# A change to a kernel

A Trainium2 kernel in raw Bass. Each change is traced through the code before it is run; then its result is given, and at the end why.

## The inputs

From the reference program:

~~~python
D_MODEL = 1024
BATCH = 1
SEQ = 512
DEPTH = 1
DEC_BATCH = 8
DEC_SEQ = 8
PAST_LEN = 2048
PAGE_SIZE = 128
N_HEADS = 8
HEAD_DIM = 64
N_KV_HEADS = 2
Q_PER_KV = N_HEADS // N_KV_HEADS
ATTN_WIDTH = N_HEADS * HEAD_DIM
CMP_BLOCK = 64
TOP_K_BLOCKS = 16
WINDOW = 512
WIN_QBLK = 128
SLC_QBLK = 32
FORCE_SCORE = 1.0e4
POOL_WIDTH = D_MODEL - ATTN_WIDTH
POOL_WINDOWS = (2, 4, 8, 16)
N_POOL_GROUPS = len(POOL_WINDOWS)
POOL_GROUP_WIDTH = POOL_WIDTH // N_POOL_GROUPS
POOL_BUF = max(POOL_WINDOWS) - 1
KV_COLS = 2 * N_KV_HEADS * HEAD_DIM
GATE_COLS = 3 * N_HEADS
IN_COLS = ATTN_WIDTH + 3 * KV_COLS + GATE_COLS + POOL_WIDTH
N_EXPERT_GROUPS = 4
EXPERTS_PER_GROUP = 4
N_EXPERTS = N_EXPERT_GROUPS * EXPERTS_PER_GROUP
D_EXPERT = 512
TOP_K_EXPERTS = 2
EPS = 1e-6
NEG = -1e30
kernel_name = 'hymba_nsa_pool_hmoe_step'
~~~

The reference program's inputs, by name, type and shape:

~~~text
x_prompt: float32 [1, 512, 1024]
x_sample: float32 [8, 8, 1024]
cache_cmp_kv: float32 [160, 128, 2, 2, 64]
cache_slc_kv: float32 [160, 128, 2, 2, 64]
state_win_kv: float32 [8, 512, 2, 2, 64]
state_pool: float32 [8, 15, 512]
page_table: int32 [8, 16]
norm1_g: float32 [1024]
w_in: float32 [1024, 1816]
q_norm_g: float32 [64]
k_norm_cmp_g: float32 [64]
k_norm_slc_g: float32 [64]
k_norm_win_g: float32 [64]
cmp_pos_emb: float32 [64, 64]
w_cmp_k: float32 [64, 64, 64]
w_cmp_v: float32 [64, 64, 64]
pool_w: float32 [4, 128, 128]
pool_scale: float32 [512]
w_out: float32 [1024, 1024]
norm2_g: float32 [1024]
w_router_group: float32 [1024, 4]
w_router_expert: float32 [1024, 16]
w_gate: float32 [16, 1024, 512]
w_up: float32 [16, 1024, 512]
w_down: float32 [16, 512, 1024]
~~~

## The kernel

This version passes the check below. Parts that the changes do not touch are left out, as marked.

~~~python
from contextlib import ExitStack
import concourse.bass as bass
import numpy as np
from concourse import mybir
F32 = mybir.dt.float32
I32 = mybir.dt.int32
ACT = mybir.ActivationFunctionType
ALU = mybir.AluOpType
X = mybir.AxisListType.X
P = 128
D = 1024
KC = D // P
SEQ, DB, DS, PAST = 512, 8, 8, 2048
NS = DB * DS
NT = SEQ + NS
TILES = 5
ROWS = [P, P, P, P, NS]
H, HD, KVH, G = 8, 64, 2, 4
PAGES = PAST // P
NPAGES = DB * PAGES
NBS = PAST // 64
NBP = SEQ // 64
COLS = 1816
WC = COLS // 4
WH = WC // 2
CCMP, CSLC, CWIN, CGATE, CU = 512, 768, 1024, 1280, 1304
WINDOWS = (2, 4, 8, 16)
NE, NG, EPG, DE = 16, 4, 4, 512
# ... lines 29 to 33 left out
EPS = 1e-6
NEG = -1e30
FINAL = (0, 1, 2, 3, 4, 7, 5)
AHEAD = 3
TINY = 1.1754943508222875e-38
# ... lines 39 to 45 stand in the diff
         ("row", P), ("tile", TILES), ("valid", TILES)]
def place(h):
    return h % G * KVH + h // G
def spread(ap, axis, n):
    shape = list(ap.shape)
# ... lines 51 to 62 stand in the diff
            each = -(-HD // count)
# ... lines 64 to 70 stand in the diff
        if bank is None:
            bank = nxt[0] % pool
            nxt[0] = bank + 1
        plan[name] = (bank, used[bank])
        used[bank] += 1
# ... lines 76 to 87 left out
    for i in range(TILES):
        add(("qT", i))
        add(("kT", i))
    add("gate_rows")
    nxt[0] = 0
# ... lines 93 to 99 stand in the diff
        for r, d in compress_steps(u):
            if d == 0:
                add(("cmp", r, 0), bank=4)
                add(("cmp", r, 1), bank=5)
        for at, names in ((AT_NORM, [("key_norm", 5)]), (AT_LOGITS, [("cmp_s", 4), ("pc_s", 5)]), (AT_SUM, [("cmp_sum", 4)]),
                          (AT_VALUES, [("vcT", 5)]), (AT_TURNED, [("pc_T", 5)])):
            if u == at:
                for name, b in names:
                    add(name, bank=b)
# ... lines 109 to 117 stand in the diff
            for c in range(5):
                if c < 4:
                    for s in range(2):
                        add(("slc_k", t, c, s))
                if c:
# ... lines 123 to 155 left out
def hybrid_step(nc, a, out, scratch):
    with ExitStack() as ctx:
        def sb(name, shape, dt=F32):
            return ctx.enter_context(nc.sbuf_tensor(name, shape, dt))
        def sem(name):
            return ctx.enter_context(nc.semaphore(name))
        def sems(name, n):
            return [sem(f"{name}{i}") for i in range(n)]
        bank = [ctx.enter_context(nc.psum_tensor(f"bank{i}", [P, 512], F32)) for i in range(8)]
# ... lines 165 to 167 left out
        def ps(name):
            return bank[plan[name][0]]
        def opened(pe, name):
            b, n = plan[name]
            if n:
                pe.wait_ge(free[b], n)
        def filled(eng, name):
            b, n = plan[name]
            eng.wait_ge(full[b], n + 1)
        def taken(eng, name):
            b, n = plan[name]
            eng.wait_ge(free[b], n + 1)
        def written(ins, name):
            ins.then_inc(full[plan[name][0]], 1)
        def read(ins, name):
            ins.then_inc(free[plan[name][0]], 1)
        arena = sb("arena", [P, 2 * KC * WC + 2 * SLOTS * P])
        proj = sb("proj", [P, TILES, COLS])
        xh = sb("xh", [P, TILES, D])
        amT = sb("amT", [P, KC, NT])
        qT = sb("qT", [P, G, SEQ + 0])
        qTs = sb("qTs", [P, G, NS])
        QB = sb("QB", [P, DB, P])
# ... lines 191 to 193 left out
        VC = sb("VC", [P, 3, P])
        mats = sb("mats", [P, 5, P])
        slc_bias = sb("slc_bias", [P, PAST])
# ... lines 197 to 204 left out
        st = sb("st", [P, 96])
        posc = sb("posc", [P, 2])
        kpb = sb("kpb", [P, KVH * NBP])
        ident, ones, upper, gsum, eones = (mats[:, i, :] for i in range(5))
# ... lines 209 to 212 left out
        def view(t, o, *shape):
            n = int(np.prod(shape))
            v = t[:, o:o + n]
            if len(shape) == 2:
                v = v.rearrange("p (a b) -> p a b", b=shape[1])
            if len(shape) == 3:
                v = v.rearrange("p (a b c) -> p a b c", b=shape[1], c=shape[2])
            return v
# ... lines 221 to 238 left out
        posr = VC[:, 0, 0:HD]
        kcr, vcr, ktmp = (view(xflat, 4160 + i * 2 * 132, 2 * 132) for i in range(3))
        cache = view(arena, 2 * KC * WC, SLOTS, 2 * P)
        def keys_of(kv, rows, slots, d):
            return cache.rearrange("p n (c h d) -> p n c h d", c=2, h=KVH)[rows, 0:slots, kv, :, d]
        SLC = 2 * 4096
# ... lines 245 to 250 stand in the diff
        ec = view(xflat, 4160, PAIRS, NBS)
        score = view(xflat, 4288, PAIRS, NBS + 1)
        pw = proj[:, 0, 0:512].rearrange("p (a b) -> p a b", b=P)
        cT = proj[:, 1, 0:512].rearrange("p (a b) -> p a b", b=P)
        co = proj[:, 2, 0:512]
        pcz = view(pflat, 4 * COLS, 4, H * NBP)
        pcm = view(pflat, 4 * COLS + 256, 4, H * NBP)
        Vblk = view(xflat, 4430, 512)
        SW, WW = PAST + NS, 512 + NS
        S = [view(arena, i * SW, SW) for i in range(2)]
# ... lines 261 to 320 left out
        ld_c3 = sem("slc_bias_loaded")
# ... lines 322 to 324 left out
        ld_cache = sem("cmp_pages_loaded")
        ld_dist = sem("dist_loaded")
        ld_pages = sems("slc_pages_loaded", 4)
        ld_values = sems("slc_values_loaded", 4)
# ... lines 329 to 346 left out
        ld_last = sem("last_cmp_pages_loaded")
# ... lines 348 to 350 left out
        extra = sem("cache_extras_ready")
# ... lines 352 to 354 left out
        kct_ready = sem("kc_transposed_ready")
        vct_ready = sem("vc_transposed_ready")
        cz = sem("cmp_logits_ready")
        ce = sem("cmp_exp_ready")
        cp = sem("cmp_p_ready")
        pcp = sem("pc_p_ready")
# ... lines 361 to 367 stand in the diff
        s_e = sem("slc_exp_ready")
        w_z = sem("win_logits_ready")
        w_e = sem("win_exp_ready")
        diag_ready = sem("diag_ready")
        qb_ready = sem("qb_ready")
# ... lines 373 to 380 left out
        qb_clear = sem("qb_cleared")
        z_clear = sem("small_areas_cleared")
# ... lines 383 to 436 left out
        def _(sp):
            def load_x(i, signal):
                src = a["x_prompt"][0, i * P:(i + 1) * P, :] if i < 4 else a["x_sample"].rearrange("b q d -> (b q) d")
                sp.dma_start(xh[0:ROWS[i], i, :], src).then_inc(signal, 16)
                if i == 4 and signal is ld_x[4]:
                    sp.dma_start(xh[NS:P, i, :], src).then_inc(signal, 16)
# ... lines 443 to 445 left out
            def load_win(c, k0=0, k1=KC, signal=None):
                src = a["w_in"].rearrange("(k p) c -> p k c", p=P)[:, k0:k1, c * WC:(c + 1) * WC]
                sp.dma_start(w_in[c % 2][:, k0:k1, :], src).then_inc(signal or ld_win[c % 2], 16)
# ... lines 449 to 454 left out
            for j, name in enumerate(("q_norm_g", "k_norm_slc_g", "k_norm_win_g")):
                sp.dma_start(gains[:, j, :], spread(a[name].rearrange("(a n) -> a n", a=1), 0, P)).then_inc(ld_c1, 16)
            for par in range(2):
                sp.dma_start(cols[64 * par:64 * par + 64, 0:1], a["k_norm_cmp_g"].rearrange("(n a) -> n a", a=1)).then_inc(ld_c1, 16)
# ... lines 459 to 464 left out
            sp.dma_start(slc_bias[:, :], a["c_bands"]).then_inc(ld_c2, 16)
            sp.dma_start(pool_w, a["pool_w"].rearrange("g c e -> c g e")).then_inc(ld_c2, 16)
            sp.dma_start(statep[0:120, :], a["state_pool"].rearrange("b r c -> (b r) c")).then_inc(ld_c2, 16)
            table_rows = a["page_table"]
            regs = [sp.alloc_register(f"page{k}") for k in range(PAGES)]
# ... lines 470 to 474 left out
            def load_cache(r, first, count):
                def one(b, k, page):
                    src = a["cache_cmp_kv"][bass.ds(page, 1), :, :, :, :].rearrange("a p c h d -> (a p) (c h d)")
                    dst = cache[:, bass.ds(b * PAGES + k - r * 64, 1), :].rearrange("p a c -> p (a c)")
                    sp.dma_start(dst, src).then_inc(ld_cache, 16)
                load_pages(4 * r + first, count, one)
            def load_wcmp(which):
                w = a["w_cmp_k"] if which == 0 else a["w_cmp_v"]
                for par in range(2):
                    sp.dma_start(w_cmp[which][64 * par:64 * par + 64, :, :], w).then_inc(ld_wcmp, 16)
# ... lines 485 to 492 left out
            for par in range(2):
                sp.dma_start(posr[64 * par:64 * par + 64, :], a["cmp_pos_emb"]).then_inc(ld_pos, 16)
# ... lines 495 to 500 left out
            def store(dst, src, signal=st_out):
                sp.dma_start(dst, src).then_inc(signal, 16)
# ... lines 503 to 514 left out
            store(kvp("new_slc_kv_prompt"), proj[:, 0:4, CSLC:CSLC + 256])
            store(kvs("new_slc_kv_sample"), proj[0:NS, 4, CSLC:CSLC + 256])
            store(kvp("new_win_kv_prompt"), proj[:, 0:4, CWIN:CWIN + 256])
            for b in range(DB):
# ... lines 519 to 525 stand in the diff
                    page = sp.snap(regs[k], min_val=0, max_val=a["cache_slc_kv"].shape[0] - 1)
                    src = a["cache_slc_kv"][bass.ds(page, 1), :, first:first + count, :, :].rearrange("a p c h d -> (a p) (c h d)")
                    sp.dma_start(pages[b % 4][:, k, first * P:(first + count) * P], src)\
                        .then_inc((ld_values if first else ld_pages)[b % 4], 16)
            def load_wst(b):
                if b >= 4:
                    filled(sp, ("win_o", b // 2 - 2))
                    sp.wait_ge(st_win[b % 4], 32)
                src = a["state_win_kv"][b].rearrange("(n p) c h d -> p n (c h d)", p=P)
                sp.dma_start(wst[b % 4], src).then_inc(ld_win_state[b % 4], 16)
# ... lines 536 to 561 stand in the diff
                    r0 = (h2 * G + g) * HD
                    sp.dma_start(w_out[64 * h2:64 * h2 + 64, g, :], a["w_out"][r0:r0 + HD, :]).then_inc(ld_wout, 16)
            sp.dma_start(w_out[:, 4:8, :], a["w_out"][512:1024, :].rearrange("(k p) c -> p k c", p=P)).then_inc(ld_wout, 16)
            for t in (2, 3):
# ... lines 566 to 570 left out
            sp.dma_start(g2b, spread(a["norm2_g"].rearrange("(a n) -> a n", a=1), 0, P)).then_inc(ld_g2, 16)
            def load_matrix(e, j, slot):
                if j < 2:
                    w = (a["w_gate"], a["w_up"])[j]
                    dst = wslot[slot].rearrange("p (k f) -> p k f", k=KC)
                    src = w[bass.ds(e, 1), :, :].rearrange("a (k p) f -> p (a k) f", p=P)
                else:
                    dst = wslot[slot].rearrange("p (k f) -> p k f", k=DE // P)
                    src = a["w_down"][bass.ds(e, 1), :, :].rearrange("a (k p) f -> p (a k) f", p=P)
                sp.dma_start(dst, src).then_inc(ld_w[slot], 16)
            load_matrix(0, 0, 2)
            load_matrix(0, 1, 3)
            sp.wait_ge(a_ready, PAIRS)
# ... lines 584 to 592 left out
            with sp.If(crowded(sp)):
                sp.wait_ge(product, 3 * NE)
                sp.wait_ge(early_added, 1)
                with sp.Fori(0, NE) as e:
                    sp.wait_ge(o_p, e * MORE)
                    for j in range(3):
                        if j < 2:
                            dst = wslot[j].rearrange("p (k f) -> p k f", k=KC)
                            src = (a["w_gate"], a["w_up"])[j][bass.ds(e, 1), :, :].rearrange("a (k p) f -> p (a k) f", p=P)
                        else:
                            dst = wslot[j].rearrange("p (k f) -> p k f", k=DE // P)
                            src = a["w_down"][bass.ds(e, 1), :, :].rearrange("a (k p) f -> p (a k) f", p=P)
                        sp.dma_start(dst, src).then_inc(o_w, 16)
            for n in range(2 * TILES):
                i, c = n % TILES, slice(n // TILES * 512, (n // TILES + 1) * 512)
                sp.wait_ge(y_ready, n + 1)
                dst = out["y_prompt"][0, i * P:(i + 1) * P, c] if i < 4 else out["y_sample"].rearrange("b q d -> (b q) d")[:, c]
                sp.dma_start(dst, xh[0:ROWS[i], i, c]).then_inc(st_res, 16)
            sp.wait_ge(st_res, 32 * TILES)
        @block.tensor
        def _(pe):
# ... lines 614 to 651 left out
            for g in range(4):
# ... lines 653 to 666 left out
                taken(pe, ("pool_s", g))
                opened(pe, ("mix_p", g))
                written(pe.matmul(ps(("mix_p", g))[:, :], pool_w[:, g, :], dT[:, 0:SEQ], start=True, stop=True), ("mix_p", g))
                opened(pe, ("mix_s", g))
# ... lines 671 to 679 stand in the diff
                        opened(pe, ("cmp", r, par))
                slots = 65 if r == 0 else SLOTS
                for par in range(2):
                    rows = slice(64 * par, 64 * par + 64)
                    for kv in range(2):
                        last = pe.matmul(ps(("cmp", r, par))[64 * kv:64 * kv + 64, 0:2 * slots], w_cmp[kv][rows, d, :],
                                         keys_of(kv, rows, slots, d), start=d == 0, stop=d == HD - 1)
# ... lines 687 to 694 left out
                    last = pe.transpose(ps(("qT", i))[:, j * P:j * P + n], proj[0:n, i, j * P:(j + 1) * P], ident[0:n, 0:n])
# ... lines 696 to 706 left out
            def beside(u):
# ... lines 708 to 711 left out
                if u == AT_LOGITS:
                    pe.wait_ge(kct_ready, 6)
                    pe.wait_ge(qb_ready, 16)
# ... lines 715 to 735 left out
                        last = pe.transpose(ps("vcT")[0:n, j * P:(j + 1) * P], vct[:, j * P:j * P + n], ident)
# ... lines 737 to 743 left out
            def cmp_values():
# ... lines 745 to 749 left out
                pe.wait_ge(vb, 16 * H)
# ... lines 751 to 760 left out
            pairs = prompt_pairs()
            def p_scores(u):
# ... lines 763 to 765 left out
                for k in range(KVH):
                    rows = slice(64 * k, 64 * k + 64)
                    opened(pe, ("p_s", u, k))
                    written(pe.matmul(ps(("p_s", u, k))[:, 0:n], qT[rows, g, i * P:(i + 1) * P], kt[rows, 0:n], start=True, stop=True),
                            ("p_s", u, k))
            def p_values(v):
# ... lines 772 to 792 stand in the diff
                    compress(r, d)
                beside(u)
# ... lines 795 to 806 stand in the diff
                    if c < 4:
                        for s in range(2):
                            b = 2 * t + s
                            if c == 0:
                                pe.wait_ge(ld_pages[b % 4], 16 * PAGES * (b // 4 + 1))
# ... lines 812 to 853 left out
            def s_values(t):
                for b in (2 * t, 2 * t + 1):
                    if b >= 4:
                        pe.wait_ge(ld_values[b % 4], 16 * PAGES)
# ... lines 858 to 882 left out
                for s in range(2):
                    o = ps(name)[:, 64 * s:64 * s + 64]
                    for k in range(PAGES):
                        c0 = (k % 4) * P + 64 * s
# ... lines 887 to 894 left out
                for s in range(2):
                    o = ps(name)[:, 64 * s:64 * s + 64]
                    for k in range(4):
                        c0 = k * P + 64 * s
# ... lines 899 to 939 left out
            def router_logits(i):
                n = ROWS[i]
                for half in range(2):
                    taken(pe, ("nT", i, half))
                opened(pe, ("logit", i))
                for k in range(KC):
                    last = pe.matmul(ps(("logit", i))[0:n, 0:NG + NE], n2T[:, k, 0:n], w_r[:, k, :], start=k == 0, stop=k == KC - 1)
# ... lines 947 to 955 stand in the diff
                    projected(i, 0)
                if i == 4:
                    projected_sample()
                if i:
# ... lines 960 to 1074 left out
        def _(sc):
# ... lines 1076 to 1079 left out
            for i in range(TILES):
# ... lines 1081 to 1083 left out
                sc.activation(view(pflat, 0, D), xh[:, i, :], ACT.Square, accum_out=st[:, i:i + 1]).then_inc(act_sq, 1)
            sc.wait_ge(ms_ready, 1)
            sc.activation(st[:, 16:21], st[:, 8:13], ACT.Sqrt).then_inc(rt_ready, 1)
            sc.wait_ge(rstd_ready, 1)
            for c in range(4):
                for i in range(TILES):
                    n = ROWS[i]
                    if (c * TILES + i) % 2 == 0:
                        filled(sc, ("in", c, i))
                        for q in range(2 if i == 4 else 0):
                            r = slice(NS * q, NS * q + NS)
                            last = sc.activation(proj[0:NS, 4, c * WC + q * WH:c * WC + (q + 1) * WH], ps(("in", c, 4))[r, 0:WH], ACT.Copy,
                                                 scale=rstd[r, 0, 4:5])
                        if i < 4:
                            last = sc.activation(proj[0:n, i, c * WC:(c + 1) * WC], ps(("in", c, i))[0:n, 0:WC], ACT.Copy,
                                                 scale=rstd[0:n, 0, i:i + 1])
                        read(last, ("in", c, i))
                if c == 2:
# ... lines 1102 to 1104 left out
                    sc.activation(qsq, proj[:, :, 0:512], ACT.Square).then_inc(heads_sq, 1)
                    sc.activation(ksq[:, :, 0:P], proj[:, :, CSLC:CSLC + P], ACT.Square).then_inc(heads_sq, 1)
                    sc.activation(ksq[:, :, P:2 * P], proj[:, :, CWIN:CWIN + P], ACT.Square).then_inc(heads_sq, 1)
                    sc.wait_ge(heads_ms, 1)
                    sc.activation(nrm[:, :, :], nrm[:, :, :], ACT.Sqrt).then_inc(heads_rt, 1)
                    sc.activation(gate[:, :, :], proj[:, :, CGATE:CGATE + 24], ACT.Exp, scale=-1.0).then_inc(g_exp, 1)
            for g in range(4):
# ... lines 1112 to 1116 left out
                read(sc.activation(amT[:, 4 + g, 0:SEQ], ps(("mix_p", g))[:, :], ACT.Copy, scale=cols[:, 1 + g:2 + g]), ("mix_p", g))
            for i in range(TILES):
                n = ROWS[i]
                dst = qT[:, :, i * P:(i + 1) * P] if i < 4 else qTs[:, :, :]
                read(copy4(("qT", i), dst, n), ("qT", i))
# ... lines 1122 to 1135 stand in the diff
                    sc.wait_ge(kc_ms, 1)
                    sc.activation(ktmp, ktmp, ACT.Sqrt).then_inc(kc_rt, 1)
                if u == AT_LOGITS:
                    sc.wait_ge(cz, 1)
                    sc.activation(ec, zc, ACT.Exp).then_inc(ce, 1)
                    sc.wait_ge(cz, 2)
                    sc.activation(pcm, pcz, ACT.Exp).then_inc(ce, 1)
                if u == AT_VALUES:
                    filled(sc, "vcT")
                    sc.activation(VC[:, 0:2, :], ps("vcT")[:, 0:2 * P].rearrange("p (a b) -> p a b", a=2), ACT.Copy)
                    read(sc.activation(VC[0:NBP, 2, :], ps("vcT")[0:NBP, 2 * P:3 * P], ACT.Copy), "vcT")
                if u == AT_TURNED:
                    filled(sc, "pc_T")
                    read(sc.activation(pcT[0:64, :, :], ps("pc_T")[0:64, :].rearrange("p (i t) -> p i t", t=P), ACT.Copy), "pc_T")
                if u < NP:
                    i, g, b = pairs[u]
                    if u == 2:
                        sc.wait_ge(st_pool, 16 * (1 + DB))
# ... lines 1154 to 1163 stand in the diff
                        kb_free(sc, t, 2 * c)
                        filled(sc, ("slc_k", t, c, 0))
                        read(sc.activation(kb[(10 * t + 2 * c) % 4], ps(("slc_k", t, c, 0))[:, :], ACT.Copy), ("slc_k", t, c, 0))
                    kb_free(sc, t, 8)
                    filled(sc, ("win_k", t, 0))
# ... lines 1169 to 1171 left out
                    sc.activation(S[t % 2], S[t % 2], ACT.Exp, bias=st[:, 80:81], scale=-1.0, accum_out=st[:, d:d + 1]).then_inc(s_e, 1)
                    sc.wait_ge(w_z, t + 1)
                    sc.activation(SN[t % 2], SN[t % 2], ACT.Exp, bias=st[:, 81:82], scale=-1.0, accum_out=st[:, d + 1:d + 2]).then_inc(w_e, 1)
# ... lines 1175 to 1195 left out
            for i in range(TILES):
                n = ROWS[i]
                if i == 4:
# ... lines 1199 to 1201 left out
                    sc.sem_inc(h_moved, 1)
# ... lines 1203 to 1205 left out
                sc.activation(view(pflat, 0, D)[0:n, :], xh[0:n, i, :], ACT.Square, accum_out=st[0:n, 8 + i:9 + i]).then_inc(h_sq, 1)
                sc.wait_ge(h_ms, i + 1)
                sc.activation(st[0:n, 16 + i:17 + i], st[0:n, 24 + i:25 + i], ACT.Sqrt).then_inc(h_rt, 1)
# ... lines 1209 to 1212 left out
            sc.activation(r1[7], r1[6], ACT.Exp).then_inc(r_exp, 1)
            BG, BU, (BX, _), BH, BY = EXPERT_BANKS
            def gathered(n):
                sc.wait_ge(xt_full, n)
                sc.activation(xgT[:, 0:4, :], BX[:, :].rearrange("p (k t) -> p k t", k=4), ACT.Copy).then_inc(xgt_ready, 1)
            def expert(it, s, last_one):
# ... lines 1219 to 1225 left out
                for half in range(2):
                    sc.wait_ge((down_half, product)[half], (e + 1, e * 3 + 3)[half])
                    sc.activation(ytok[:, half * 512:(half + 1) * 512], BY[half][:, :], ACT.Copy).then_inc(y_taken, 1)
# ... lines 1229 to 1231 left out
                sc.dma_start(scratch["y"].rearrange("(r e) d -> r e d", e=NE - 1)[0:P, bass.ds(e, 1), :], ytok.rearrange("p (a d) -> p a d", a=1)).then_inc(st_y, 16)
# ... lines 1233 to 1239 left out
            with sc.If(more):
                with sc.Fori(0, NE) as e:
                    with sc.Fori(0, MORE) as t:
                        n = e * MORE + t
                        sc.wait_ge(o_x, n + 1)
                        sc.activation(xgT[:, 0:4, :], BX[:, :].rearrange("p (k t) -> p k t", k=4), ACT.Copy).then_inc(o_xc, 1)
# ... lines 1246 to 1252 left out
                        dst = scratch["more_y"].rearrange("(r e) d -> r e d", e=NE)[bass.ds(t * P, P), bass.ds(e, 1), :]
                        sc.dma_start(dst, more_rows.rearrange("p (a d) -> p a d", a=1)).then_inc(o_st, 16)
        @block.vector
        def _(ve):
            steps = [0]
            def link(ins):
                steps[0] += 1
                ins.then_inc(dve, 1)
                ve.wait_ge(dve, steps[0])
            def bc(ap, n):
                return spread(ap.rearrange("p (a b) -> p a b", b=1), 2, n)
            def gained(i):
                n = ROWS[i]
                for half in range(2):
                    filled(ve, ("xT", i, half))
                    src = ps(("xT", i, half))[:, :].rearrange("p (k t) -> p k t", k=4)[:, :, 0:n]
# ... lines 1269 to 1347 left out
            def gates_of(i, b):
                return gate[:, i, :].rearrange("p (k j b) -> p j k b", k=KVH, j=G)[:, :, :, b]
            def turned(src, dst, signal):
                s3 = src.rearrange("p (n h) -> p n h", h=2)
                d3 = dst.rearrange("p (n r) -> p n r", r=2)
                for h in range(2):
                    for par in range(2):
                        ve.tensor_copy(d3[64 * h:64 * h + 64, :, par], s3[64 * par:64 * par + 64, :, h]).then_inc(signal, 1)
# ... lines 1356 to 1358 left out
            def beside(u):
                if u == AT_NORM:
# ... lines 1361 to 1363 left out
                    ve.sem_inc(kc_ms, 1)
                if u == AT_KEYS:
# ... lines 1366 to 1370 left out
                    ve.wait_ge(kct_ready, 4)
                    for h in range(KVH):
                        ve.tensor_copy(kpb[64 * h:64 * h + 64, h * NBP:(h + 1) * NBP], KCT[64 * h:64 * h + 64, DB * NBS:NBALL])\
                            .then_inc(kct_ready, 1)
                    turned(vcr, vct, vct_ready)
                if u == AT_LOGITS:
# ... lines 1377 to 1381 left out
                    ve.tensor_tensor(zc, zc, bc(st[:, 0:4], NBS), ALU.subtract).then_inc(cz, 1)
# ... lines 1383 to 1407 left out
                if u == AT_SUM:
                    filled(ve, "cmp_sum")
                    ve.wait_ge(z_clear, 1)
# ... lines 1411 to 1419 left out
            pairs = prompt_pairs()
            ve.wait_ge(g_ready, 1)
            ve.wait_ge(ld_dist, 16)
            def logits_of(u):
                i, g, b = pairs[u]
                n = (i + 1) * P
                for k in range(KVH):
                    c = 32 + 2 * (u % 4) + k
                    if u >= 4:
                        filled(ve, ("p_T", u - 4, k))
# ... lines 1430 to 1451 stand in the diff
                        for par in range(2):
                            taken(ve, ("cmp", r, par))
                        if r == 1:
                            ve.tensor_tensor(ktmp, kcr, kcr, ALU.mult).then_inc(kc_sq, 1)
                beside(u)
                if u < NP:
                    i, g, b = pairs[u]
                    if u == 2:
                        ve.wait_ge(st_pool, 16 * (1 + DB))
# ... lines 1461 to 1466 stand in the diff
                    if t == 1:
                        ve.wait_ge(z_clear, 3)
                        ve.wait_ge(cp, 1)
                        for s in range(2):
                            for tp in range(2):
                                c0 = (2 * tp + s) * NBS
# ... lines 1473 to 1492 left out
                            read(ve.tensor_copy(kb[(10 * t + 2 * c + 1) % 4], ps(("slc_k", t, c, 1))[:, :]), ("slc_k", t, c, 1))
# ... lines 1494 to 1503 left out
                    ve.tensor_reduce(st[:, 80:81], st[:, 84:89], X, ALU.min).then_inc(s_z, 1)
# ... lines 1505 to 1508 left out
                    read(ve.tensor_tensor_reduce(Wb[:, 0:512], ps(("win_s", t))[:, :], table["win_bias"], -1.0, 3e38, ALU.add,
                                                 ALU.min, st[:, 90:91]), ("win_s", t))
                    filled(ve, ("neww_s", t))
                    read(ve.tensor_tensor_reduce(Wb[:, 512:WW], ps(("neww_s", t))[:, 0:NS], nb, -1.0, 3e38, ALU.add, ALU.min,
                                                 st[:, 91:92]), ("neww_s", t))
# ... lines 1514 to 1521 stand in the diff
                        taken(ve, ("pc_o", g))
                        ve.sem_inc(p_a, 1)
                if t:
                    p = t - 1
# ... lines 1526 to 1546 left out
                    read(ve.tensor_tensor(t2, ps(("slc_o", p))[:, 0:P], bcs[:, P:2 * P], ALU.mult), ("slc_o", p))
# ... lines 1548 to 1561 left out
            for i in range(TILES):
# ... lines 1563 to 1572 left out
                ve.sem_inc(h_ready, 1)
                def rows_of_router():
                    for half in range(2):
                        filled(ve, ("nT", i, half))
                        src = ps(("nT", i, half))[:, :].rearrange("p (k t) -> p k t", k=4)[:, :, 0:n]
                        read(ve.tensor_tensor(n2T[:, 4 * half:4 * half + 4, 0:n], src, bc(g2[:, 4 * half:4 * half + 4], n), ALU.mult),
                             ("nT", i, half))
                def normed_rows():
                    ve.wait_ge(h_sq, i + 1)
                    ve.tensor_scalar(st[0:n, 24 + i:25 + i], st[0:n, 8 + i:9 + i], 1.0 / D, EPS, ALU.mult, ALU.add).then_inc(h_ms, 1)
# ... lines 1583 to 1714 left out
            ve.sem_inc(early_added, 1)
# ... lines 1716 to 1733 left out
            for n in range(2 * TILES):
# ... lines 1735 to 1737 left out
                ve.tensor_tensor(x, bank[FINAL[n % 7]][0:ROWS[i], :], x, ALU.add).then_inc(y_ready, 1)
        @block.gpsimd
        def _(po):
            counts = {}
            def alone(ins, signal):
                n = counts[id(signal)] = counts.get(id(signal), 0) + 1
                ins.then_inc(signal, 1)
                po.wait_ge(signal, n)
# ... lines 1746 to 1764 left out
            po.wait_ge(ld_pos, 32)
            alone(po.tensor_copy(cache[:, 64, :].rearrange("p (a d) -> p a d", d=HD),
                                 spread(posr.rearrange("p (a d) -> p a d", a=1), 1, 4)), extra)
            for i in range(TILES):
# ... lines 1769 to 1823 stand in the diff
            for e in range(NE):
                if e >= 2:
                    po.wait_ge(xt_full, e - 1)
                po.indirect_dma_start(xg[e % 2], None, scratch["n2"], bass.IndirectOffsetOnAxis(idx[:, e:e + 1], 0))\
# ... lines 1828 to 1836 left out
            with po.If(crowded(po)):
# ... lines 1838 to 1845 left out
                with po.Fori(0, NE) as e:
                    with po.Fori(0, MORE) as t:
# ... lines 1848 to 1850 left out
                        src = scratch["tokens"].rearrange("(r e) a -> r (e a)", e=NE)[bass.ds(t * P + P, P), bass.ds(e, 1)]
                        po.dma_start(over_idx[:, :], src, allow_slow_non_contiguous=True).then_inc(o_idx, 16)
# ... lines 1853 to 1859 left out
                for i in range(TILES):
# ... lines 1861 to 1863 left out
                    for k in range(2):
                        po.indirect_dma_start(over_yb[k][0:m, :], None, scratch["more_y"],
                                              bass.IndirectOffsetOnAxis(row_i[0:m, 1, k, i:i + 1], 0)).then_inc(o_yl, 16)
# ... lines 1867 to 1869 left out
            po.wait_ge(st_pool, 16 * (1 + DB))
N_C1 = 16 * (1 + 3 + 2 + 4 + 2 + 1 + 1)
N_OUT = 3 + 3 + DB
def tables():
# ... lines 1874 to 1915 left out
    for g, w in enumerate(WINDOWS):
# ... lines 1917 to 1921 left out
        ds = tok[None, :] % 8 - tok[:, None] % 8
# ... lines 1923 to 1949 left out
def kernel(**inputs):
# ... lines 1951 to 1954 left out
    for name, value in [(n, inputs[n]) for n in _INS] + list(tables().items()):
        value = np.ascontiguousarray(value)
        arrays[f"in_{name}"] = value
        ins[name] = nc.dram_tensor(f"in_{name}", value.shape, mybir.dt.from_np(value.dtype), kind="ExternalInput").ap()
    for name, shape in _OUTS:
        outs[name] = nc.dram_tensor(f"out_{name}", shape, F32, kind="ExternalOutput").ap()
    scratch = {"n2": nc.dram_tensor("normed_rows", (NT, D), F32).ap(),
               "tokens": nc.dram_tensor("token_of_slot", (NE * CAP, 1), I32).ap(),
               "y": nc.dram_tensor("expert_rows", (EARLY, D), F32).ap(),
               "more_y": nc.dram_tensor("more_expert_rows", (NE * MORE * P, D), F32).ap()}
# ... lines 1965 to 1967 left out
~~~

## The check

Each version is built for the chip and then run in the instruction-level simulator with its race detector on. The run must end, and the outputs must be finite and agree with the reference within bounds. A version can fail by a data race, a semaphore race, a deadlock, NaN or inf, wrong values, a read of memory that it has not written, or a refusal by the build. The simulator fills memory that was never written with NaN and refuses most reads of bytes that still belong to an earlier tile.

## Change 1, to the kernel above

~~~diff
--- before.py
+++ after.py
@@ -39,7 +39,7 @@
 PAIRS = 4
 SLOTS = 68
 NBALL = NPAGES * 2 + NBP
-CMP_UNITS = [(0, 4), (18, 4)]
+CMP_UNITS = [(0, 6), (17, 4)]
 SLOPES = [2.0 ** -(h + 1) for h in range(H)]
 SMALL = [("bias_c", NBS), ("new_bias", PAIRS * NS), ("win_bias", 512), ("head", 24), ("pc_bias", 4 * H * NBP), ("slope", H), ("inv_slope", H),
          ("prio", NE), ("prio4", NG), ("expert", NE), ("token", TILES),
@@ -51,12 +51,14 @@
     shape[axis] = n
     return ap.broadcast_to(shape)
 def prompt_pairs():
-    return [(i, 2 * gp + e, b) for i in (3, 2, 1, 0) for gp in range(2) for b in range(2) for e in range(2)]
+    return [(i, 2 * gp + e, b) for i in (3, 2, 1, 0) for b in range(2) for gp in range(2) for e in range(2)]
 NP = len(prompt_pairs())
+NW = NP // 4
 def values_at(u):
     return u // 2 - 1 if u >= 2 and u % 2 == 0 else None
-def turned_out_at(u):
-    return prompt_pairs()[2 * values_at(u - 1)][0] if u % 8 == 1 and u > 1 else None
+def fourth_at(u, lead):
+    w, rest = (u - lead) // 4, (u - lead) % 4
+    return w if u >= lead and rest == 0 and w < NW else None
 def compress_steps(u):
     for r, (first, count) in enumerate(CMP_UNITS):
         if first <= u < first + count:
@@ -64,7 +66,7 @@
             return [(r, d) for d in range((u - first) * each, min(HD, (u - first + 1) * each))]
     return []
 AT_NORM, AT_KEYS, AT_LOGITS, AT_PROBS, AT_SUM, AT_MASK, AT_VALUES, AT_TURNED = \
-    23, 24, 26, 27, 28, 29, 25, 29
+    22, 23, 25, 26, 27, 28, 24, 28
 def psum_plan():
     plan, used, nxt = {}, [0] * 8, [0]
     def add(name, bank=None, pool=8):
@@ -93,7 +95,7 @@
     for u in range(AHEAD):
         for k in range(KVH):
             add(("p_s", u, k), bank=k)
-    for u in range(NP + 1):
+    for u in range(NP + 3):
         if u + AHEAD < NP:
             for k in range(KVH):
                 add(("p_s", u + AHEAD, k), bank=k)
@@ -109,9 +111,12 @@
         if u < NP:
             for k in range(KVH):
                 add(("p_T", u, k), bank=2 + k)
-        if u % 8 == 2:
-            i = prompt_pairs()[2 * values_at(u)][0]
-            add(("p_o", i), bank=6 + i % 2)
+        w = fourth_at(u, 6)
+        if w is not None:
+            add(("p_w", w), bank=6 + w % 2)
+        w = fourth_at(u, 2)
+        if w is not None:
+            add(("p_o", w), bank=6 + w % 2)
     nxt[0] = 0
     for t in range(PAIRS + 1):
         if t < PAIRS:
@@ -245,6 +250,8 @@
         pages = [view(arena, SLC + i * 4096, PAGES, 2 * P) for i in range(4)]
         pS = [view(arena, 4096 + i * 1024, KVH, 512) for i in range(3)] + [view(slc_bias, 0, KVH, 512)]
         dist = view(slc_bias, 3 * 512, 512)
+        shares = view(slc_bias, 2 * 512, 2 * G, HD)
+        second = sb("second_branch", [P, G, P])
         pT = [proj[:, 0:4, c:c + 512] for c in (0, CU)]
         vct = view(xflat, 4688, NBALL)
         zc = view(xflat, 4952, PAIRS, NBS)
@@ -361,7 +368,7 @@
         vb = sem("vblk_ready")
         p_e = sem("prompt_exp_ready")
         p_w = sem("prompt_weights_ready")
-        p_g = sem("prompt_rows_weighted")
+        p_g = sem("prompt_weights_spread")
         p_a = sem("prompt_cmp_added")
         st_pool = sem("new_pool_prompt_stored")
         s_z = sem("slc_logits_ready")
@@ -519,7 +526,12 @@
                 store(out["new_win_kv_sample"][b, 504:512].rearrange("q c h d -> q (c h d)"), proj[8 * b:8 * b + 8, 4, CWIN:CWIN + 256])
             for par in range(2):
                 filled(sp, ("cmp", 0, par))
-            load_cache(1, 0, 3)
+            for b in (4, 5):
+                sp.load(regs, table_rows[b:b + 1, :])
+                for k in range(PAGES):
+                    page = sp.snap(regs[k], min_val=0, max_val=a["cache_cmp_kv"].shape[0] - 1)
+                    src = a["cache_cmp_kv"][bass.ds(page, 1), :, :, :, :].rearrange("a p c h d -> (a p) (c h d)")
+                    sp.dma_start(cache[:, (b - 4) * PAGES + k, :], src).then_inc(ld_cache, 16)
             def load_slc(b, first, count):
                 sp.load(regs, table_rows[b:b + 1, :])
                 for k in range(PAGES):
@@ -536,26 +548,22 @@
             for par in range(2):
                 filled(sp, ("cmp", 1, par))
             load_slc(0, 0, 2)
-            load_slc(1, 0, 2)
             load_wst(0)
             load_wst(1)
-            load_slc(2, 0, 2)
-            load_slc(3, 0, 2)
-            load_wst(2)
-            load_wst(3)
             for k in range(KVH):
                 filled(sp, ("p_T", NP - 1, k))
             sp.dma_start(slc_bias[:, :], a["c_slc_bias"]).then_inc(ld_c3, 16)
+            load_slc(2, 0, 2)
+            load_wst(2)
+            load_wst(3)
             for t in range(2, PAIRS):
                 filled(sp, ("slc_k", t - 2, 3, 1))
-                for b in (2 * t, 2 * t + 1):
-                    load_slc(b, 0, 1)
+                load_slc(2 * t, 0, 1)
             for t in range(2, PAIRS):
                 filled(sp, ("slc_o", t - 2))
                 for b in (2 * t, 2 * t + 1):
                     load_wst(b)
-                for b in (2 * t, 2 * t + 1):
-                    load_slc(b, 1, 1)
+                load_slc(2 * t, 1, 1)
             filled(sp, ("slc_o", 2))
             for g in range(G):
                 for h2 in range(KVH):
@@ -671,9 +679,9 @@
                 written(pe.matmul(ps(("mix_s", g))[:, 0:NS], pool_w[:, g, :], dT[:, SEQ:NT], start=True, stop=True), ("mix_s", g))
             def compress(r, d):
                 if d == 0:
-                    pe.wait_ge(ld_cache, (r * 48 + 64) * 16)
+                    pe.wait_ge(ld_cache, (r * 32 + 64) * 16)
                     if r == 1:
-                        pe.wait_ge(ld_last, PAGES * 16)
+                        pe.wait_ge(ld_last, 2 * PAGES * 16)
                     pe.wait_ge(extra, r + 1)
                     pe.wait_ge(ld_wcmp, 64)
                     for par in range(2):
@@ -772,21 +780,28 @@
                 i, g, b = pairs[2 * v]
                 for k in range(KVH):
                     taken(pe, ("p_T", 2 * v + 1, k))
-                if g == b == 0:
-                    opened(pe, ("p_o", i))
+                if g == 0:
+                    opened(pe, ("p_o", v // 2))
                 v0 = (CSLC, CWIN)[b] + P
                 for c in range(i + 1):
                     for k in range(KVH):
-                        last = pe.matmul(ps(("p_o", i))[64 * k:64 * k + 64, g * P:(g + 2) * P], proj[:, c, v0 + 64 * k:v0 + 64 * k + 64],
-                                         pT[v % 2][:, c, k * 256:(k + 1) * 256], start=b == c == 0, stop=b == 1 and c == i)
-                if g == 2 and b == 1:
-                    written(last, ("p_o", i))
+                        last = pe.matmul(ps(("p_o", v // 2))[64 * k:64 * k + 64, g * P:(g + 2) * P],
+                                         proj[:, c, v0 + 64 * k:v0 + 64 * k + 64], pT[v % 2][:, c, k * 256:(k + 1) * 256],
+                                         start=c == 0, stop=c == i)
+                if g == 2:
+                    written(last, ("p_o", v // 2))
+            def p_shares(w):
+                pe.wait_ge(p_g, w + 1)
+                opened(pe, ("p_w", w))
+                for g in range(G):
+                    last = pe.transpose(ps(("p_w", w))[:, g * P:(g + 1) * P], shares[:, 2 * g:2 * g + 2, :].rearrange("p k d -> p (k d)"), ident)
+                written(last, ("p_w", w))
             for i in range(4):
                 taken(pe, ("qT", i))
                 taken(pe, ("kT", i))
             for u in range(AHEAD):
                 p_scores(u)
-            for u in range(NP + 1):
+            for u in range(NP + 3):
                 if u + AHEAD < NP:
                     p_scores(u + AHEAD)
                 for r, d in compress_steps(u):
@@ -795,12 +810,14 @@
                 if u < NP:
                     i, g, b = pairs[u]
                     for k in range(KVH):
-                        pe.wait_ge(p_g, 2 * u + k + 1)
+                        pe.wait_ge(p_e, 2 * u + k + 1)
                         opened(pe, ("p_T", u, k))
                         for c in range(i + 1):
                             last = pe.transpose(ps(("p_T", u, k))[:, c * P:(c + 1) * P], pS[u % 4][:, k, c * P:(c + 1) * P], ident)
                         written(last, ("p_T", u, k))
-                if values_at(u) is not None:
+                if fourth_at(u, 6) is not None:
+                    p_shares(fourth_at(u, 6))
+                if values_at(u) is not None and u <= NP:
                     p_values(values_at(u))
             def s_scores(t):
                 for c in range(5):
@@ -947,9 +964,7 @@
                 written(last, ("logit", i))
             for i in range(TILES + 1):
                 if i == 0:
-                    pe.wait_ge(p_a, G)
-                    for j in range(4):
-                        taken(pe, ("p_o", j))
+                    pe.wait_ge(p_a, NW + G)
                 if i == 4:
                     pe.wait_ge(a_ready, PAIRS)
                 if i < 4:
@@ -1122,14 +1137,16 @@
             pairs = prompt_pairs()
             def p_exp(u):
                 n = (pairs[u][0] + 1) * P
+                if u % 4 == 0 and u >= 8:
+                    sc.wait_ge(p_g, u // 4 - 1)
                 for k in range(KVH):
-                    c = 2 * (u % 4) + k
+                    m, d = 32 + 2 * (u % 4) + k, 40 + 2 * (u % 8) + k
                     taken(sc, ("p_s", u, k))
                     z = pS[u % 4][:, k, 0:n]
-                    sc.activation(z, z, ACT.Exp, bias=st[:, 32 + c:33 + c], scale=-1.0, accum_out=st[:, 40 + c:41 + c]).then_inc(p_e, 1)
+                    sc.activation(z, z, ACT.Exp, bias=st[:, m:m + 1], scale=-1.0, accum_out=st[:, d:d + 1]).then_inc(p_e, 1)
             for u in range(AHEAD):
                 p_exp(u)
-            for u in range(NP + 2):
+            for u in range(NP + 3):
                 if u + AHEAD < NP:
                     p_exp(u + AHEAD)
                 if u == AT_NORM:
@@ -1154,10 +1171,14 @@
                     filled(sc, ("p_T", u, 0))
                     src = ps(("p_T", u, 0))[:, 0:(i + 1) * P].rearrange("p (c q) -> p c q", q=P)
                     read(sc.activation(pT[u // 2 % 2][:, 0:i + 1, u % 2 * P:u % 2 * P + P], src, ACT.Copy), ("p_T", u, 0))
-                i = turned_out_at(u)
-                if i is not None:
-                    filled(sc, ("p_o", i))
-                    read(sc.activation(amT[:, 0:4, i * P:(i + 1) * P], ps(("p_o", i))[:, :].rearrange("p (g q) -> p g q", q=P), ACT.Copy), ("p_o", i))
+                w = fourth_at(u, 5)
+                if w is not None:
+                    i, g, b = pairs[4 * w]
+                    filled(sc, ("p_o", w))
+                    if b == 1 and w >= 2:
+                        sc.wait_ge(p_a, w - 1)
+                    dst = amT[:, 0:4, i * P:(i + 1) * P] if b == 0 else second[:, :, :]
+                    read(sc.activation(dst, ps(("p_o", w))[:, :].rearrange("p (g q) -> p g q", q=P), ACT.Copy), ("p_o", w))
             for t in range(PAIRS + 1):
                 if t < PAIRS:
                     for c in range(4):
@@ -1430,22 +1451,34 @@
                     filled(ve, ("p_s", u, k))
                     read(ve.tensor_tensor_reduce(pS[u % 4][:, k, 0:n], ps(("p_s", u, k))[:, 0:n], dist[:, SEQ - n:SEQ], -SLOPES[g + G * k], 3e38,
                                                  ALU.add, ALU.min, st[:, c:c + 1]), ("p_s", u, k))
-            def weights_of(u):
-                i, g, b = pairs[u]
-                c = 2 * (u % 4)
-                ve.wait_ge(p_e, 2 * u + 2)
-                link(ve.reciprocal(st[:, 48 + c:50 + c], st[:, 40 + c:42 + c]))
-                ve.tensor_tensor(st[:, 48 + c:50 + c], st[:, 48 + c:50 + c], gates_of(i, b + 1)[:, g, :], ALU.mult).then_inc(p_w, 1)
-            logits_of(0)
-            logits_of(1)
-            weights_of(0)
-            logits_of(2)
-            weights_of(1)
-            for u in range(NP + 1):
+            def weights_of(w):
+                i, g, b = pairs[4 * w]
+                d = st[:, 40 + 8 * (w % 2):48 + 8 * (w % 2)]
+                ve.wait_ge(p_e, 8 * w + 8)
+                link(ve.reciprocal(d, d))
+                d3 = d.rearrange("p (j k) -> p j k", k=KVH)
+                ve.tensor_tensor(d3, d3, gates_of(i, b + 1), ALU.mult).then_inc(p_w, 1)
+            def share_of(w):
+                i, g, b = pairs[4 * w]
+                taken(ve, ("p_o", w))
+                filled(ve, ("p_w", w))
+                share = ps(("p_w", w))[:, :].rearrange("p (g q) -> p g q", q=P)
+                first = amT[:, 0:4, i * P:(i + 1) * P]
+                if b == 0:
+                    read(ve.tensor_tensor(first, first, share, ALU.mult), ("p_w", w))
+                    taken(ve, ("p_w", w))
+                    ve.sem_inc(p_a, 1)
+                    return
+                read(ve.tensor_tensor(second[:, :, :], second[:, :, :], share, ALU.mult), ("p_w", w))
+                taken(ve, ("p_w", w))
+                ve.tensor_tensor(first, first, second[:, :, :], ALU.add).then_inc(p_a, 1)
+            for u in range(AHEAD):
+                logits_of(u)
+            for u in range(NP + 3):
                 if u + AHEAD < NP:
                     logits_of(u + AHEAD)
-                if u + 2 < NP:
-                    weights_of(u + 2)
+                if fourth_at(u, 2) is not None:
+                    weights_of(fourth_at(u, 2))
                 for r, (first, count) in enumerate(CMP_UNITS):
                     if u == first + count:
                         raw(r)
@@ -1461,6 +1494,8 @@
                     filled(ve, ("p_T", u, 1))
                     src = ps(("p_T", u, 1))[:, 0:(i + 1) * P].rearrange("p (c q) -> p c q", q=P)
                     read(ve.tensor_copy(pT[u // 2 % 2][:, 0:i + 1, 256 + u % 2 * P:256 + u % 2 * P + P], src), ("p_T", u, 1))
+                if fourth_at(u, 6) is not None:
+                    share_of(fourth_at(u, 6))
             for t in range(PAIRS + 1):
                 if t < PAIRS:
                     Sb, Wb = S[t % 2], SN[t % 2]
@@ -1514,8 +1549,6 @@
                     taken(ve, ("neww_s", t))
                     ve.tensor_reduce(st[:, 81:82], st[:, 90:92], X, ALU.min).then_inc(w_z, 1)
                 if t == 1:
-                    for i in range(4):
-                        taken(ve, ("p_o", i))
                     for g in range(G):
                         filled(ve, ("pc_o", g))
                         read(ve.tensor_tensor(amT[:, g, 0:SEQ], ps(("pc_o", g))[:, :], amT[:, g, 0:SEQ], ALU.add), ("pc_o", g))
@@ -1769,55 +1802,74 @@
                 taken(po, ("in", 3, i))
                 taken(po, ("in", 2, i))
             pairs = prompt_pairs()
-            last_page = [po.alloc_register(f"last_page{k}") for k in range(PAGES)]
-            po.load(last_page, a["page_table"][DB - 1:DB, :])
-            def weighted(u):
-                n = (pairs[u][0] + 1) * P
-                po.wait_ge(p_w, u + 1)
-                for k in range(KVH):
-                    c = 48 + 2 * (u % 4) + k
-                    z = pS[u % 4][:, k, 0:n]
-                    po.tensor_scalar(z, z, st[:, c:c + 1], None, ALU.mult).then_inc(p_g, 1)
-                po.wait_ge(p_g, 2 * u + 2)
-            def query_block(s, h, g):
-                c0 = 64 * s + 32 * h + 8 * g
-                src = qTs[64 * h:64 * h + 64, g, :].rearrange("p (t s q) -> p s t q", s=2, q=DS)[:, s]
-                alone(po.tensor_copy(QB[64 * h:64 * h + 64, s::2, c0:c0 + DS], src), qb_ready)
-            def last_pages(first, count):
-                for k in range(first, first + count):
-                    page = po.snap(last_page[k], min_val=0, max_val=a["cache_cmp_kv"].shape[0] - 1)
+            page_regs = [po.alloc_register(f"pool_page{k}") for k in range(PAGES)]
+            def spread_weights(w):
+                po.wait_ge(p_w, w + 1)
+                if w:
+                    filled(po, ("p_w", w - 1))
+                d = st[:, 40 + 8 * (w % 2):48 + 8 * (w % 2)]
+                alone(po.tensor_copy(shares, spread(d.rearrange("p (h a) -> p h a", a=1), 2, HD)), p_g)
+            def cmp_pages(b):
+                po.load(page_regs, a["page_table"][b:b + 1, :])
+                for k in range(PAGES):
+                    page = po.snap(page_regs[k], min_val=0, max_val=a["cache_cmp_kv"].shape[0] - 1)
                     src = a["cache_cmp_kv"][bass.ds(page, 1), :, :, :, :].rearrange("a p c h d -> (a p) (c h d)")
-                    po.dma_start(cache[:, 48 + k, :], src).then_inc(ld_last, 16)
-            for u in range(NP):
-                weighted(u)
-                if u == 0:
-                    taken(po, ("qT", 4))
-                    po.wait_ge(qb_clear, 1)
-                if u < 4:
-                    for g in range(G):
-                        query_block(u // 2, u % 2, g)
-                if u == CMP_UNITS[0][0] + CMP_UNITS[0][1]:
-                    for par in range(2):
-                        filled(po, ("cmp", 0, par))
-                    alone(po.tensor_copy(cache[:, 64:68, :], proj[:, 0:4, CCMP:CCMP + 2 * P]), extra)
-                if 6 <= u < 14:
-                    last_pages(2 * (u - 6), 2)
-                if u == AT_KEYS + 2:
-                    po.wait_ge(kct_ready, 6)
-                    alone(po.memset(score, 1.0e4), z_clear)
-                if u == AT_VALUES + 3:
-                    taken(po, "vcT")
-                    alone(po.memset(Vblk[0:64, :], 0.0), z_clear)
-                    for h in range(H):
-                        po.dma_start(Vblk[8 * place(h):8 * place(h) + 8, 64 * place(h):64 * place(h) + 64],
-                                     VC[0:8, 2, 64 * (h // G):64 * (h // G) + 64]).then_inc(vb, 16)
-            filled(po, ("p_o", 0))
-            alone(po.memset(pw, 0.0), z_clear)
-            for b in range(DB):
+                    po.dma_start(cache[:, (b - 4) * PAGES + k, :], src).then_inc(ld_last, 16)
+            def slc_pages(b, first, count):
+                po.load(page_regs, a["page_table"][b:b + 1, :])
+                for k in range(PAGES):
+                    page = po.snap(page_regs[k], min_val=0, max_val=a["cache_slc_kv"].shape[0] - 1)
+                    src = a["cache_slc_kv"][bass.ds(page, 1), :, first:first + count, :, :].rearrange("a p c h d -> (a p) (c h d)")
+                    po.dma_start(pages[b % 4][:, k, first * P:(first + count) * P], src)\
+                        .then_inc((ld_values if first else ld_pages)[b % 4], 16)
+            def store_windows(b):
                 po.wait_ge(ld_win_state[b % 4], 16 * (b // 4 + 1))
                 dst = out["new_win_kv_sample"][b].rearrange("q c h d -> q (c h d)")
                 po.dma_start(dst[0:120, :], wst[b % 4][8:P, 0, :]).then_inc(st_win[b % 4], 16)
                 po.dma_start(dst[120:504, :].rearrange("(n p) c -> p n c", p=P), wst[b % 4][:, 1:4, :]).then_inc(st_win[b % 4], 16)
+            taken(po, ("qT", 4))
+            po.wait_ge(qb_clear, 1)
+            for s in range(2):
+                for h in range(KVH):
+                    for g in range(G):
+                        c0 = 64 * s + 32 * h + 8 * g
+                        src = qTs[64 * h:64 * h + 64, g, :].rearrange("p (t s q) -> p s t q", s=2, q=DS)[:, s]
+                        alone(po.tensor_copy(QB[64 * h:64 * h + 64, s::2, c0:c0 + DS], src), qb_ready)
+            spread_weights(0)
+            for par in range(2):
+                filled(po, ("cmp", 0, par))
+            alone(po.tensor_copy(cache[:, 64:68, :], proj[:, 0:4, CCMP:CCMP + 2 * P]), extra)
+            cmp_pages(6)
+            spread_weights(1)
+            cmp_pages(7)
+            for w in range(2, 5):
+                spread_weights(w)
+            for par in range(2):
+                filled(po, ("cmp", 1, par))
+            slc_pages(1, 0, 2)
+            spread_weights(5)
+            po.wait_ge(kct_ready, 6)
+            alone(po.memset(score, 1.0e4), z_clear)
+            spread_weights(6)
+            taken(po, "vcT")
+            alone(po.memset(Vblk[0:64, :], 0.0), z_clear)
+            for h in range(H):
+                po.dma_start(Vblk[8 * place(h):8 * place(h) + 8, 64 * place(h):64 * place(h) + 64],
+                             VC[0:8, 2, 64 * (h // G):64 * (h // G) + 64]).then_inc(vb, 16)
+            slc_pages(3, 0, 2)
+            spread_weights(7)
+            filled(po, ("p_o", NW - 1))
+            alone(po.memset(pw, 0.0), z_clear)
+            for b in range(4):
+                store_windows(b)
+            for t in range(2, PAIRS):
+                filled(po, ("slc_k", t - 2, 3, 1))
+                slc_pages(2 * t + 1, 0, 1)
+            for t in range(2, PAIRS):
+                filled(po, ("slc_o", t - 2))
+                slc_pages(2 * t + 1, 1, 1)
+                for b in (2 * t, 2 * t + 1):
+                    store_windows(b)
             po.wait_ge(idx_ready, 1)
             po.wait_ge(n_stored[0], 48)
             po.wait_ge(n_stored[1], 32)
~~~

### Trace

1. The hunks, in order.
- `CMP_UNITS` becomes (0,6),(17,4): compression steps, PSUM banks 4 and 5.
- `prompt_pairs` is reordered so that u = 4w+g, with b = w%2. `NW` = 32/4 = 8, and `fourth_at` is new.
- The `AT_*` steps move one earlier.
- The plan loop runs to u = 34; `p_o` w sits at u = 4w+2 and `p_w` w at u = 4w+6, both in bank 6+w%2.
- `shares` is a new view of `slc_bias` at column 1024; `second` is a new SBUF tensor of 2 KiB a partition; `p_g` is renamed.
- SP loads cmp pages of b = 4, 5 (`ld_cache`) and only even-b slc pages; the `c_slc_bias` load moves ahead of `load_slc(2, 0, 2)`.
- PE: new `ld_cache` and `ld_last` counts, `p_values` per w, `p_shares`, transposes gated on `p_e`, final wait `p_a >= NW + G`.
- ACT: sums go to `st[:, 40:56]`, with a `p_g` wait; `p_o` is copied to `amT` or `second`.
- DVE: `weights_of(w)`, `share_of(w)`; the `taken(p_o)` waits at t == 1 are removed.
- Pool: `spread_weights`, `cmp_pages`, `slc_pages`, `store_windows` in a new order.

2. Is compression complete and are its counts right? `each` = ceil(64/6) = 11 over u = 0..5 reaches d = 63; round 1 takes 16 a step over u = 17..20. Round 1 fills slots 0..31 from SP (32 DMAs, wait (32+64)·16) and slots 32..63 from Pool (32 DMAs, wait `2 * PAGES * 16`). Both engines issue after `filled(("cmp", 0, par))`, so round 0's wait of 64·16 cannot be met by later loads. `raw(1)` falls at u = 21, ahead of `AT_NORM` = 22.

3. Do banks 6 and 7 alternate as planned? Bank 6 holds `p_o` 0 (u=2), `p_w` 0 (6), `p_o` 2 (10); bank 7 holds `p_o` 1 (6), `p_w` 1 (10), up to `p_w` 7 (34). PE writes `p_o` w at u = 4w+2 and 4w+4, ACT reads it at 4w+5, and `opened(pe, ("p_w", w))` waits for that read. The g = 2 group's `start=c == 0` comes after the g = 0 group has finished. The Trainium skill, "PSUM — Partial Sum Buffer", says such a first matmul clears bits and leaves data, so columns 0:256 survive.

4. Are the sums in `st` reused safely? Exp u accumulates into column 40+2·(u%8)+k, so w owns 8 columns in (g, k) order, which matches `d3` and `gates_of`. `weights_of(0)` waits `p_e >= 8`, `weights_of(7)` waits 64, the total. `p_exp(8)` waits `p_g >= 1`, the copy of w = 0; `p_exp(28)` waits 6, the copy of w = 5. Each is the last reader of the columns being overwritten.

5. Can the `p_g` chain deadlock? `spread_weights(w)` needs DVE step 4w+2 and PE step 4w+2; its first consumers are ACT step 4w+5 and PE step 4w+6. Between the spreads, Pool's other waits on other engines are cmp 0 (PE u=5) before w=1, cmp 1 (u=20) before w=5, `kct_ready >= 6` (DVE u=23) before w=6 and `vcT` (ACT u=24) before w=7. `cmp_pages(7)` precedes spread 2, well ahead of PE u = 17. Every producer step lies below its consumer step, so no cycle forms.

6. Is `second` overwritten early? ACT at w = 3 waits `p_a >= 2`, and the second increment rides on the add of `share_of(1)`; w = 7 waits 6. The increment of `share_of(2)` follows `taken(ve, ("p_w", 2))`. The count reaches 8 after the loop and 12 after the four `pc_o` adds, which agrees with `NW + G`. `share_of` has one PSUM input, which is legal.

7. Who else touches the bytes of `shares`? It covers `slc_bias[:, 1024:1536]`, between `pS[3]` (0:1024) and `dist` (1536:2048). Between windows the order holds: `filled(po, ("p_w", w - 1))` precedes the rewrite, and `pe.wait_ge(p_g, w + 1)` precedes the transposes. The first write follows `p_w >= 1`, hence PE's score matmuls, which come after the pooling section.

8. Is the last window ordered against the reload of `slc_bias`? SP runs `filled(sp, ("p_T", NP - 1, k))` and then `sp.dma_start(slc_bias[:, :], a["c_slc_bias"])`, which writes all 2048 columns. `p_T` 31 is written at PE step u = 31. SP's earlier waits are `filled(sp, ("cmp", 1, par))` only; `load_wst(0)` and `load_wst(1)` wait for nothing, since b < 4. That wait covers `pS[3]` and `dist`, whose last readers lead to `p_T` 31, and it covers `p_shares(6)` at u = 30. It does not cover w = 7. `spread_weights(7)` writes `shares` after `p_w >= 8` and `p_w` 6 filled, and neither `p_T` 31 nor SP waits for `p_g >= 8`. `p_shares(7)` reads `shares` at u = 34, three steps after the signal that releases the DMA, and PE's printed waits there are `p_g` and a free bank, not `ld_c3`. The DMA write therefore has no order with Pool's write or with PE's four transposes. Depending on timing, the weights of window 7 are replaced by bias, or bias columns 1024:1536 are replaced by weights. These lines are all printed, and the conflict exists on every schedule.

9. The slc pages. `pages` spans arena 8192..24576 inside `cache` (7264..24672), and Pool waits for cmp 1 before `slc_pages(1, 0, 2)`. Each of `ld_pages[b % 4]` and `ld_values[b % 4]` gets 16 DMAs a batch, and the second batch follows `slc_k` or `slc_o` of t-2, as on SP. `store_windows(0..3)` precedes the `st_win >= 32` waits of `load_wst(4..7)`.

10. The small areas. `score` (4288..4420) is cleared after `kct_ready >= 6` and ends below `vcr` at 4424; `Vblk` follows `taken(po, "vcT")`; `pw` follows `p_o` 7, the last reader of `pT`. `z_clear` still counts 1, 2, 3 in that order.

11. The removed waits at t == 1. The last writer of `amT[:, 0:4, 0:128]` is now DVE's add in `share_of(7)`, and the `pc_o` adds read it on the same engine after `taken(ve, ("neww_s", t))`, a wait on a later DVE instruction. The skill page of step 3 calls that queue strict FIFO. This point lies after step 8 in any case.

12. Space. Several allocations are left out, so the SBUF total with the extra 2 KiB cannot be formed.

13. Weighing. Counts, banks and the wait chain close. The one open fault is step 8: the `c_slc_bias` DMA against `shares` for w = 7, unordered on every schedule. Wrong values would follow from it, but the race detector should stop the run first. A refusal for space remains a small unseen risk. The forecast is a data race in SBUF on `slc_bias[:, 1024:1536]`.

Verdict before the run: it fails with a data race (chance of passing: 4 in 100).

### Result

The version failed with a data race.

~~~text
RaceCondition: Single-core race (core 0)
WRITE(slc_bias) without proper synchronization with prior op WRITE(slc_bias) that updates slc_bias_loaded to 16, but this WRITE only waited on slc_bias_loaded >= 0. The prior op is SDMA packets on HWDGE queue of SP (qSPDynamicHW) engines 0,1,2,3,4,5,6,7,8,9,10,11,12,13,14,15 (#175 on engine 0).
Prior Instruction I-1059 :  SP DMACopy wait:S[bank_full3]>=39 out=[dt.float32@slc_bias_set:[[2048, 128], [1, 2048]]] in=[dt.float32@in_c_slc_bias_set:[[2048, 128], [1, 2048]]] queue=qSPDynamicHW mode=Copy oob_is_err=True cce_op=AluOpType.bypass single_packet=False ant_dge_precooked=True  update:S[slc_bias_loaded]+=16
Current Instruction I-7324 :  PL TensorCopy wait:S[bank_full6]>=15 out=[dt.float32@slc_bias_set+1024:[[2048, 128], [1, 512]]] in=[dt.float32@st_set+48:[[96, 128], [1, 8], [0, 64]]]  update:S[prompt_weights_spread]++1
~~~

## Trying a fix

Step 8 holds. Prior I-1059 is the `c_slc_bias` DMA, whose last wait is `bank_full3>=39`, `p_T` 31. Current I-7324 is `spread_weights(7)` writing `shares` at column 1024, with only `bank_full6>=15`. SP must wait for the filled `p_w` 7, which covers both Pool's write and PE's reads.

~~~diff
--- before.py
+++ after.py
@@ -553,4 +553,5 @@
             for k in range(KVH):
                 filled(sp, ("p_T", NP - 1, k))
+            filled(sp, ("p_w", NW - 1))
             sp.dma_start(slc_bias[:, :], a["c_slc_bias"]).then_inc(ld_c3, 16)
             load_slc(2, 0, 2)
~~~

PE signals `p_w` 7 after its four transposes of `shares`, which follow `p_g >= 8`, so one wait orders the DMA after both users. The `p_T` waits still cover `pS[3]` and `dist`. No producer of `p_w` 7 needs a load that SP issues later, so no cycle is seen. No count or space changes. The remaining risk is a second fault in the sample section or in left-out lines, hidden until now. Chance of passing: 83 in 100.

The patched version passed the check.

The run confirms that waiting for `p_w` 7 cures the reported race (not run on a chip). `bank_full6>=15` is the one wait printed on the copy; Pool's `po.wait_ge(p_w, w + 1)` also precedes it, and neither wait orders the copy after the DMA. SP now also holds back `load_slc(2, 0, 2)`, `load_wst(2)` and `load_wst(3)`, which the kernel before change 1 issued ahead of its `p_T` waits; they could be placed ahead again (not run; the place of `wst` is in left-out lines).

## Why change 1 failed

The rule comes from the message: two writes to the same bytes, one of them by a DMA that another engine issues, need a wait between them, in one direction or the other. Before the change the DMA's wait was enough, because the last uses of `pS[3]` and `dist` precede the last `p_T` and no printed view used columns 1024:1536.

A chip could be harmed too (not run): the Trainium skill, "DMA: Bandwidth & Descriptors", says only the full completion count tells that data has landed. Pool's copy does not wait for that count, and SP does not wait for the copy, so bias or weights could be overwritten.

The trace in hindsight. The forecast was right, and step 8 decided it. One phrase there is false: "SP's earlier waits are `filled(sp, ("cmp", 1, par))` only". SP also runs `filled(sp, ("cmp", 0, par))` before it; that wait covers PE step 5 and does not change the finding.

Step 7's order against the pooling section rested on left-out lines. Step 11 argued from a wait on a later DVE instruction together with FIFO order, not from a wait on the add itself; the patched version keeps those lines and passes, which settles the checker only. The space doubt of step 12 is settled: this version built, and the patched version allocates nothing more.

To carry over. When a change adds a view inside a tensor that a later DMA reloads whole, find the view's last write and last read before the reload and check that the wait releasing the DMA comes after both. In a loop lengthened past that wait's step, the last trip can escape it.
